# A change to a kernel

A Trainium2 kernel in raw Bass. Each change is traced through the code before it is run; then its result is given, and at the end why.

## The inputs

From the reference program:

~~~python
D_MODEL = 1024
BATCH = 1
SEQ = 1024
DEPTH = 1
ATTN_HEADS = 16
ATTN_KV_HEADS = 4
ATTN_HEAD_DIM = 64
ATTN_GROUPS = ATTN_HEADS // ATTN_KV_HEADS
ATTN_WIDTH = ATTN_HEADS * ATTN_HEAD_DIM
ATTN_KV_WIDTH = ATTN_KV_HEADS * ATTN_HEAD_DIM
WINDOW = 128
ATTN_BLOCK = 128
MLSTM_HEADS = 8
MLSTM_QK_DIM = 64
MLSTM_V_DIM = 128
MLSTM_QK_WIDTH = MLSTM_HEADS * MLSTM_QK_DIM
MLSTM_V_WIDTH = MLSTM_HEADS * MLSTM_V_DIM
MLSTM_CHUNK = 64
CONV_WIDTH = 4
FORGET_BIAS_LO = 3.0
FORGET_BIAS_HI = 6.0
M_INIT = -1e30
RMS_EPS = 1e-6
SPLIT_SIZES = (ATTN_WIDTH, ATTN_KV_WIDTH, ATTN_KV_WIDTH, ATTN_WIDTH,
               MLSTM_QK_WIDTH, MLSTM_QK_WIDTH, MLSTM_V_WIDTH, MLSTM_HEADS, MLSTM_HEADS,
               MLSTM_V_WIDTH, MLSTM_V_WIDTH, D_MODEL, D_MODEL)
SPLIT_IDX = tuple(sum(SPLIT_SIZES[:i + 1]) for i in range(len(SPLIT_SIZES) - 1))
PROJ_WIDTH = sum(SPLIT_SIZES)
F_GATE_OFFSET = sum(SPLIT_SIZES[:8])
kernel_name = 'hybrid_swa_sink_mlstm_gated_merge'
def setup_inputs(seed: int = 0) -> dict:
    key = jax.random.key(seed)
    ks = jax.random.split(key, 12)
    nrm = jax.random.normal
    x = nrm(ks[0], (BATCH, SEQ, D_MODEL), jnp.float32)
    norm_w = 1.0 + 0.02 * nrm(ks[1], (DEPTH, D_MODEL), jnp.float32)
    w_in = nrm(ks[2], (DEPTH, D_MODEL, PROJ_WIDTH), jnp.float32) * (D_MODEL ** -0.5)
    b_in = 0.01 * nrm(ks[3], (DEPTH, PROJ_WIDTH), jnp.float32)
    b_in = b_in.at[:, F_GATE_OFFSET:F_GATE_OFFSET + MLSTM_HEADS].add(
        jnp.linspace(FORGET_BIAS_LO, FORGET_BIAS_HI, MLSTM_HEADS, dtype=jnp.float32))
    attn_sinks = 0.5 * nrm(ks[4], (DEPTH, ATTN_HEADS), jnp.float32)
    conv_w = nrm(ks[5], (DEPTH, CONV_WIDTH, 2 * MLSTM_QK_WIDTH), jnp.float32) * (CONV_WIDTH ** -0.5)
    conv_b = 0.01 * nrm(ks[6], (DEPTH, 2 * MLSTM_QK_WIDTH), jnp.float32)
    mlstm_norm_w = 1.0 + 0.02 * nrm(ks[7], (DEPTH, MLSTM_V_WIDTH), jnp.float32)
    w_branch_attn = nrm(ks[8], (DEPTH, ATTN_WIDTH, D_MODEL), jnp.float32) * (ATTN_WIDTH ** -0.5)
    w_branch_mlstm = nrm(ks[9], (DEPTH, MLSTM_V_WIDTH, D_MODEL), jnp.float32) * (MLSTM_V_WIDTH ** -0.5)
    w_out = nrm(ks[10], (DEPTH, D_MODEL, D_MODEL), jnp.float32) * (D_MODEL ** -0.5)
    final_norm_w = 1.0 + 0.02 * nrm(ks[11], (D_MODEL,), jnp.float32)
    return {'x': x, 'norm_w': norm_w, 'w_in': w_in, 'b_in': b_in, 'attn_sinks': attn_sinks,
            'conv_w': conv_w, 'conv_b': conv_b, 'mlstm_norm_w': mlstm_norm_w,
            'w_branch_attn': w_branch_attn, 'w_branch_mlstm': w_branch_mlstm,
            'w_out': w_out, 'final_norm_w': final_norm_w}
def setup_inputs(seed=0):
    import zlib
    import numpy as np
    out = dict(_drawn_inputs(seed))
    spreads = {}
    factors = {'norm_w': 6.757,
     'attn_sinks': 200.0,
     'conv_b': 64.0,
     'mlstm_norm_w': 110.849,
     'final_norm_w': 22.621}
    for name, (base, spread) in spreads.items():
        noise = np.random.default_rng([zlib.crc32(name.encode()), seed]).standard_normal(out[name].shape)
        drawn = base * np.exp(spread * noise) if base else spread * noise
        out[name] = __import__('jax').numpy.asarray(drawn.astype(out[name].dtype))
    for name, factor in factors.items():
        out[name] = (out[name] * factor).astype(out[name].dtype)
    return out
~~~

## The kernel

This version passes the check below. Parts that the changes do not touch are left out, as marked.

~~~python
import concourse.bass as bass
from concourse import mybir
from contextlib import ExitStack
F32 = mybir.dt.float32
F32R = mybir.dt.float32r
BF16 = mybir.dt.bfloat16
I8 = mybir.dt.int8
ALU = mybir.AluOpType
ACT = mybir.ActivationFunctionType
AXX = mybir.AxisListType.X
ds = bass.ds
P = 128
D = 1024
T = 1024
KT = D // P
# ... lines 16 to 18 left out
MH, MK, MV = 8, 64, 128
PAIRS = MH // 2
EPS = 1e-6
NEG = -1e30
BANK = 512
KB = 1024
# ... lines 25 to 30 left out
TERMS = 3
MMS = 2 * KT * TERMS
KH = KT // 2
PRODUCT = KH * TERMS
PAIR = 7 * PRODUCT
WPAIRS = 32
BPAIRS = KT // 2
SPAIRS = WPAIRS + BPAIRS
ROWS_OF = ((3, 4), (1, 2), (0, 5), (6, 7))
# ... lines 40 to 58 left out
def final(i, count):
    return isinstance(i, int) and i == count - 1
# ... lines 61 to 69 left out
def build(nc, x, norm_w, w_in, b_in, sinks, conv_w, conv_b, mnorm_w, wba, wbm, w_out, fnorm_w, out):
    ctx = ExitStack()
    with ctx:
# ... lines 73 to 76 left out
        W_AT = H_AT + 112 * KB
        EV_AT = W_AT + 34 * KB
# ... lines 79 to 82 left out
        def sb(name, shape, dt=F32):
            size = 4 if dt in (F32, F32R) else 2 if dt == BF16 else 1
            for n in shape[1:]:
                size *= n
            offset = kept[0]
            kept[0] += (size + 31) // 32 * 32
            return at(name, offset, shape, dt)
# ... lines 90 to 93 left out
        h22, s1, s4 = h_block("h22", 4), h_block("s1", 5), h_block("s4", 6)
# ... lines 95 to 105 left out
        BLOCKS = (h11, s2, h12, s3, h22, s1, s4)
        u_raw = [h_full(f"u_raw{n}", n, 1) for n in range(7)]
# ... lines 108 to 113 left out
        w11 = at("w11", W_AT, [P, KH, P])
        w21 = at("w21", W_AT + 2 * KB, [P, KH, P])
        w12 = at("w12", W_AT + 4 * KB, [P, KH, P])
        w22 = at("w22", W_AT + 6 * KB, [P, KH, P])
        t1 = at("t1", W_AT + 8 * KB, [P, KH, P])
        t2 = at("t2", W_AT + 10 * KB, [P, KH, P])
        t4 = at("t4", W_AT + 12 * KB, [P, KH, P])
# ... lines 121 to 123 left out
        ring2, ring3, ring4 = ring(2, 14), ring(3, 18), ring(4, 22)
        ring0, ring1 = ring(0, 26), ring(1, 30)
# ... lines 126 to 135 left out
        ev = at("ev", EV_AT, [P, 2, T])
# ... lines 137 to 192 left out
        rstd = sb("rstd", [P, 2 * NB])
# ... lines 194 to 197 left out
        neg_max = sb("neg_max", [P, GR])
        sink_in = sb("sink_in", [P, GR])
        sink_exp = sb("sink_exp", [P, GR])
        row_sum = sb("row_sum", [P, GR])
        row_inv = sb("row_inv", [P, GR])
        tok_gate = sb("tok_gate", [P, NB, 4, 2])
        pair_decay = sb("pair_decay", [P, NB])
        pair_norm = sb("pair_norm", [P, 2])
# ... lines 206 to 211 stand in the diff
        BANKS = [[0, 2, 4, 5, 6, 7, 1, 3], [4, 5, 1, 3, 6, 7, 4, 5]]
        FRESH = 6
        X = [4, 5, 6, 7]
        UM_POOL = 3
# ... lines 216 to 218 left out
        scr_k = nc.dram_tensor("k_scratch", [KV, HD, T], F32).ap()
        scr_v = nc.dram_tensor("v_scratch", [KV, P, NB, HD], F32).ap()
        scr_c = nc.dram_tensor("c_scratch", [MH, T], F32).ap()
        scr_if = nc.dram_tensor("gates_scratch", [2, MH, T], F32).ap()
        scr_end = nc.dram_tensor("ends_scratch", [2, MH * NB, 1], F32).ap()
        scr_before = nc.dram_tensor("before_scratch", [MH, NB], F32).ap()
        scr_decay = nc.dram_tensor("decay_scratch", [MH * NB, 1], F32).ap()
# ... lines 226 to 231 stand in the diff
        scr_g = nc.dram_tensor("gm_scratch", [KT, P, T], F32).ap()
        params_in = sem("params_in")
# ... lines 234 to 251 left out
        s_hi = sem("s_hi")
# ... lines 253 to 263 left out
        w11_in = sem("w11_in")
        w21_in = sem("w21_in")
        w12_in = sem("w12_in")
        w22_in = sem("w22_in")
        sum_made = sem("sum_made")
        w1_hi = sem("w1_hi")
        w2_hi = sem("w2_hi")
        w3_hi = sem("w3_hi")
        w4_hi = sem("w4_hi")
        w5_hi = sem("w5_hi")
        w6_hi = sem("w6_hi")
        w7_hi = sem("w7_hi")
        w1_ready = sem("w1_ready")
        w2_ready = sem("w2_ready")
        w3_ready = sem("w3_ready")
        w4_ready = sem("w4_ready")
        w5_ready = sem("w5_ready")
        w6_ready = sem("w6_ready")
        w7_ready = sem("w7_ready")
        p1_done = sem("p1_done")
# ... lines 284 to 331 left out
        m_var = sem("m_var")
        m_root = sem("m_root")
# ... lines 334 to 342 left out
        us_made = sem("us_made")
        us_out = sem("us_out")
        u_in = [sem(f"u_in{n}") for n in range(7)]
        u_hi = sem("u_hi")
        u_split = sem("u_split")
# ... lines 348 to 367 left out
        passed = sem("passed")
# ... lines 369 to 371 left out
        def token_half(h):
            return slice(h * BANK, (h + 1) * BANK)
# ... lines 374 to 387 left out
        def roots(o, tiles):
            first = 0 if o % 2 else 4
# ... lines 390 to 408 left out
        TURNED = X[3]
# ... lines 410 to 429 left out
        w_cols = w_in.rearrange("(k p) n -> p k n", p=P)
        wba_cols = wba.rearrange("(k p) n -> p k n", p=P)
# ... lines 432 to 436 left out
        def _(sp):
            for t in range(4):
                sp.dma_start(xs[:, t, :], x_rows[:, t, :]).then_inc(x_in[t], 16)
            sp.dma_start(w_raw[0][:], w_cols[:, :, K0:K0 + P]).then_inc(w_in_sem[0], 16)
# ... lines 441 to 443 left out
            sp.dma_start(w_raw[GATES][:, :, 0:8], w_cols[:, :, MI0:MF0]).then_inc(w_in_sem[GATES], 16)
            sp.dma_start(w_raw[GATES][:, :, 32:40], w_cols[:, :, MF0:MO0]).then_inc(w_in_sem[GATES], 16)
# ... lines 446 to 448 left out
            for t, c in ((2, K0 + P), (3, V0), (4, V0 + P)):
                sp.wait_ge(w_split, t - 1)
                sp.dma_start(w_raw[slot(t)][:], w_cols[:, :, c:c + P]).then_inc(w_in_sem[slot(t)], 16)
            sp.wait_ge(w_split, 4)
            sp.dma_start(w12[:], w_cols[:, 0:KH, Q0 + P:Q0 + 2 * P]).then_inc(w12_in, 16)
            sp.dma_start(w22[:], w_cols[:, KH:KT, Q0 + P:Q0 + 2 * P]).then_inc(w22_in, 16)
# ... lines 455 to 461 left out
            sp.dma_start(w11[:], w_cols[:, 0:KH, Q0:Q0 + P]).then_inc(w11_in, 16)
            sp.dma_start(w21[:], w_cols[:, KH:KT, Q0:Q0 + P]).then_inc(w21_in, 16)
# ... lines 464 to 467 left out
            sp.dma_start(chunk_ends[:], scr_end.rearrange("e (h c) a -> h e (c a)", c=NB)).then_inc(g_moved, 16)
            sp.wait_ge(g_scan, 2)
# ... lines 470 to 494 stand in the diff
                if not later(g):
                    sp.wait_ge(g_scan, 3)
# ... lines 497 to 510 left out
            def mlstm_weights(p):
# ... lines 512 to 519 left out
                sp.sem_inc(passed, 1)
                for j in range(2):
                    sp.dma_start(ev[:, j, :], scr_u[ds(p + KH * j, 1)].rearrange("a p n -> p (a n)")).then_inc(us_in, 16)
                pair_weights(i + 3, GM0 + 2 * P * p, GM0 + P + 2 * P * p)
# ... lines 524 to 532 stand in the diff
                    src = scr_u[KH * rows:KH * rows + KH, :, token_half(half)]
# ... lines 534 to 545 stand in the diff
            for a in range(1, BPAIRS):
                branch_weights(a)
            def second_branch_weights(t):
                sp.dma_start(w_raw[slot(t)][:], wbm_cols[:, :, (t - BM) * P:(t - BM + 1) * P]).then_inc(w_in_sem[slot(t)], 16)
            def u_block(n):
                sp.dma_start(UM_f[:, n, 1], scr_m[2 * n:2 * n + 2].rearrange("a p n -> p a n")).then_inc(u_in[n], 16)
            sp.wait_ge(mu_out, 16 * PAIRS)
            sp.wait_ge(w3_ready, SPAIRS)
# ... lines 554 to 558 left out
            def weights(t0, tiles):
                cols = [c if isinstance(c, int) else sp.snap(c) for _, _, c in tiles]
                need = [n if isinstance(n, int) else sp.snap(n) for n in (t0 + j - 1 for j, _, _ in tiles)]
                for (j, src, _), c, n in zip(tiles, cols, need):
                    sp.wait_ge(w_split, n)
                    sp.sem_inc(passed, 1)
                    s = slot(BM + j)
                    sp.dma_start(w_raw[s][:], src[:, :, ds(c, P)]).then_inc(w_in_sem[s], 16)
            def output_weights(blocks):
                for half, dst in blocks:
                    first = BANK if dst in (f_o21, f_o22) else 0
                    sp.dma_start(dst[:], wo_rows[:, KH * half:KH * half + KH, first:first + BANK]).then_inc(wo_in, 16)
# ... lines 571 to 620 left out
        def _(pool):
# ... lines 622 to 650 left out
            def add(dst, a, b, op=ALU.add):
                return nc.gpsimd.tensor_tensor(flat(dst), flat(a), flat(b), op)
            def low(raw_or_sum, ring_slot):
                hi, lo = ring_slot
                return nc.gpsimd.tensor_tensor(flat(lo[:]), flat(raw_or_sum[:]), flat(hi[:]).bitcast(F32), ALU.subtract)
            pool.wait_ge(first_w_hi, 1)
            for part, made in ((slice(0, KH), first_w_lo), (slice(KH, KT), w_split)):
                nc.gpsimd.tensor_tensor(flat(w_lo[0][:, part, :]), flat(w_raw[0][:, part, :]),
                                        flat(w_hi[0][:, part, :]).bitcast(F32), ALU.subtract).then_inc(made, 1)
# ... lines 660 to 666 left out
            def sums(i, hook=None):
                pool.drain()
                pool.wait_ge(w11_in, 16 * i + 16)
                pool.wait_ge(w12_in, 16 * i + 16)
                add(t1[:], w12[:], w11[:], ALU.subtract).then_inc(sum_made, 1)
                pool.drain()
                pool.wait_ge(w22_in, 16 * i + 16)
                add(t2[:], w22[:], t1[:], ALU.subtract).then_inc(sum_made, 1)
                add(w12[:], w22[:], w12[:], ALU.subtract).then_inc(sum_made, 1)
                if hook is not None:
                    hook()
                if later(i):
                    pool.wait_ge(w1_hi, i + 1)
                    low(w11, ring0).then_inc(w1_ready, 1)
                pool.wait_ge(w6_hi, i + 1)
                low(t2, ring1).then_inc(w6_ready, 1)
                pool.wait_ge(w21_in, 16 * i + 16)
                add(t4[:], w21[:], t2[:], ALU.subtract).then_inc(sum_made, 1)
            pool.wait_ge(w1_hi, 1)
# ... lines 686 to 708 stand in the diff
                nc.gpsimd.tensor_tensor(a22, a21, a22, ALU.add)
                nc.gpsimd.tensor_tensor(a21, a11, a21, ALU.subtract)
                pool.drain()
                nc.gpsimd.tensor_tensor(a11, a22, a11, ALU.subtract)
# ... lines 713 to 735 stand in the diff
            def split_tiles(i):
                for j in range(2):
# ... lines 738 to 741 left out
            with pool.Fori(1, KT // 2) as i:
# ... lines 743 to 750 left out
            o_sum(o_t1, 0, 1, 0, 0, 0, every).then_inc(sum_made, 1)
            pool.wait_ge(w1_hi, SPAIRS + 1)
            sub(o_ring[0][1][:], merged_part(0, 0, 0), o_ring[0][0][:].bitcast(F32)).then_inc(w1_ready, 1)
# ... lines 754 to 760 left out
            o_sum(o_t2, 1, 1, None, o_t1, 0, late).then_inc(sum_made, 1)
            o_sum(o_t3, 1, 1, 0, 1, 0, late).then_inc(sum_made, 1)
            pool.drain()
            o_sum(o_t4, 1, 0, None, o_t2, 0, late).then_inc(sum_made, 1)
            pool.wait_ge(w6_hi, SPAIRS + 1)
            sub(o_ring[1][1][:], o_t2[:], o_ring[1][0][:].bitcast(F32)).then_inc(w6_ready, 1)
            pool.wait_ge(merged_rest, 1)
            for o in range(1, OPAIRS):
                i = SPAIRS + o
                pool.wait_ge(w7_ready, i)
                o_sum(o_t3, 1, 1, 0, 1, o, every).then_inc(sum_made, 1)
# ... lines 772 to 787 left out
        def _(pe):
# ... lines 789 to 903 left out
            def product_7(i, lo, hi, third):
                if lo == 0:
                    pe.wait_ge(w7_ready, i + 1)
# ... lines 907 to 913 left out
            def product_4(i, lo, hi, third):
                if lo == 0:
                    pe.wait_ge(w4_ready, i + 1)
                    pe.wait_ge(a_copied if third is None else b_out, i + 1)
# ... lines 918 to 920 left out
            def product_5(i, lo, hi, third):
                if lo == 0:
                    pe.wait_ge(w5_ready, i + 1)
                    pe.wait_ge(b_out if third is None else c11_out, i + 1)
# ... lines 925 to 927 left out
            def product_3(i, lo, hi, third):
                if lo == 0:
                    pe.wait_ge(w3_ready, i + 1)
                    pe.wait_ge(c11_out if third is None else c_out, i + 1)
                mm = terms(product_bank(6, third), ring4, s4, lo, hi)
                if hi == PRODUCT:
                    mm.then_inc(p3_done, 1)
            ORDER = (product_1, product_6, product_2, product_7, product_4, product_5, product_3)
            def pairs(i0, lo, hi, thirds=False, blocks=None):
# ... lines 937 to 947 stand in the diff
            pe.wait_ge(s_ready, 3)
            pairs(0, PRODUCT, 2 * PRODUCT)
# ... lines 950 to 955 left out
            def scores(n):
                for j in range(2):
                    for half in range(2):
                        first = n * P if n == 0 else (n - 1) * P + 64 * half
# ... lines 960 to 968 left out
            def attention_step(g):
                i0 = 1 + 3 * g
# ... lines 971 to 1035 left out
            def mlstm_step(p):
                i0 = 13 + 5 * p
# ... lines 1038 to 1123 left out
            def branch(t, s, part, first=None, freed=False, highs=None):
                pe.wait_ge(w_split, t + 1)
                pe.wait_ge(tile_out, t - 1)
                for m in range(MMS):
# ... lines 1128 to 1145 left out
                    if first and term == (1 if highs else 0) and b == 0:
                        first(k)
                    w = (w_hi, w_hi, w_lo)[term][s]
                    mm = nc.tensor.matmul(ps[:, 2 * s + b, :], w[:, k, :], part(k)[(0, 1, 0)[term]][:, token_half(b)],
                                          start=starts, stop=stops)
                    if freed and b == 1 and term == TERMS - 1 and k in (1, 3, 5):
                        mm.then_inc(um_free, 1)
                mm.then_inc(tile_done, 1)
            def um_landed(k):
# ... lines 1155 to 1163 stand in the diff
                branch(BM + 2 * i, 1, um_part, None if later(i) else um_landed, highs=None if later(i) else um_high)
                if not later(i):
                    pe.wait_ge(c12_out, SPAIRS)
                branch(BM + 1 + 2 * i, 0, um_part, None, final(i, KT // 2))
            ended(pe, KT // 2, branch_m_step)
            def output_pair(o):
                i = SPAIRS + o
                bank_a, bank_b, bank_c, bank_d = O_BANKS[o % 2]
                def w2_rest():
                    pe.wait_ge(w2_ready, i + 2)
                pe.wait_ge(w1_ready, i + 1)
# ... lines 1175 to 1180 left out
                terms(bank_a, o_ring[0], o11, 0, PRODUCT).then_inc(p1_done, 1)
                if o == 0:
                    pe.wait_ge(w2_ready, i + 1)
                    terms(bank_c, o_ring[2], o12, 0, PRODUCT, late=w2_rest).then_inc(p2_done, 1)
                pe.wait_ge(w6_ready, i + 1)
                terms(bank_b, o_ring[1], o_s2, 0, PRODUCT).then_inc(p6_done, 1)
                if o:
                    pe.wait_ge(w2_ready, i + 2)
                    terms(bank_c, o_ring[2], o12, 0, PRODUCT).then_inc(p2_done, 1)
                pe.wait_ge(w4_ready, i + 1)
# ... lines 1191 to 1194 left out
                pe.wait_ge(w7_ready, i + 1)
# ... lines 1196 to 1198 left out
                pe.wait_ge(w5_ready, i + 1)
# ... lines 1200 to 1217 left out
        def _(act):
# ... lines 1219 to 1370 left out
            def attention_step(g):
                i0 = 1 + 3 * g
# ... lines 1373 to 1416 left out
                for n in range(NB + 3):
# ... lines 1418 to 1449 left out
                    if n == (7 if final(g, KV) else 9):
                        act.wait_ge(u_half, g + 1)
                        act.dma_start(scr_u[ds(2 * g, 2)].rearrange("a p n -> p a n")[:, :, token_half(0)],
                                      silu_z[:, :, token_half(0)]).then_inc(u_half_out, 16)
# ... lines 1454 to 1457 left out
                act.dma_start(scr_u[ds(2 * g, 2)].rearrange("a p n -> p a n")[:, :, token_half(1)],
                              silu_z[:, :, token_half(1)]).then_inc(u_out, 16)
                retire(3 * PAIR)
            ended(act, KV, attention_step)
            def load_c_rows(p):
                act.drain()
                for j in range(2):
                    act.dma_start(c_rows[j][:], scr_c[ds(2 * p + j, 1)].rearrange("a n -> (a n)").partition_broadcast(P))\
# ... lines 1466 to 1468 left out
            def mlstm_step(p):
                i0 = 13 + 5 * p
                last = final(p, PAIRS)
# ... lines 1472 to 1478 stand in the diff
                            act.wait_ge(gm_out, 16 * p)
                        else:
                            act.wait_ge(ga_out, 16 * KV)
                    after(q, i0, ev_part(0, 0))
                def after_mz(q):
# ... lines 1484 to 1488 left out
                    after(q, i0 + 1, mz_dest(0, 0))
                def after_o(q):
                    if q == 0:
                        act.wait_ge(m_conv, 2 * (p + 1))
                    after(q, i0 + 2, raw_part(0, 0))
                def after_gm(q):
                    if q == 0:
                        act.drain()
# ... lines 1497 to 1509 stand in the diff
                        act.wait_ge(mz_used, 6 * (p + 1))
                    after(q, i0 + 4, raw_part(0, 0))
# ... lines 1512 to 1524 left out
                def tanh_z(m):
                    j, h = m % 2, m // 2
                    if m == 0:
                        act.drain()
                        act.wait_ge(c12_out, i0 + 2)
# ... lines 1530 to 1533 left out
                def first_tap(j, dst):
                    A(dst[:], raw[:, j, 3:T + 3], ACT.Identity, scale=par[:, ds(R_CONVW + 8 * 3 + 4 * j + p, 1)],
                      bias=par[:, ds(R_CONVB + 4 * j + p, 1)]).then_inc(m_tap, 1)
# ... lines 1537 to 1540 left out
                act.wait_ge(c21_out, i0)
                first_tap(0, conv_q)
                act.wait_ge(c12_out, i0)
# ... lines 1544 to 1552 left out
                if later(p):
                    act.dma_start(scr_m[ds(2 * p - 2, 2)].rearrange("a p n -> p a n"), mz[:]).then_inc(mu_out, 16)
# ... lines 1555 to 1573 left out
                        ins = A(junk[:], v1[:, c, j, 0:MV], ACT.Square, scale=den_inv[:, c, j:j + 1],
                                accum_out=sumsq[:, 2 * c + j:2 * c + j + 1])
                    return ins
# ... lines 1577 to 1583 stand in the diff
                        place_v(1)
                    if c > 1:
                        m = c - 1
                        act.wait_ge(m_prod, 8 * p + c)
                        act.wait_ge(m_state, 8 * p + m)
                        for j in range(2):
                            ins = A(inter[:, j, :], inter_ps(slice(0, P), j), ACT.Copy, scale=tok_gate[:, m, 1, j:j + 1])
# ... lines 1591 to 1605 left out
                        if c in z_chunks:
                            tanh_z(z_chunks.index(c))
# ... lines 1608 to 1618 stand in the diff
                act.dma_start(scr_g[ds(2 * p, 2)].rearrange("a p n -> p a n"), ev[:]).then_inc(gm_out, 16)
            def block_high(n):
                act.wait_ge(u_in[n], 16)
                A(BLOCKS[n][0][:], u_raw[n][:], ACT.Copy).then_inc(u_hi, 1)
            ended(act, PAIRS, mlstm_step)
            act.wait_ge(ga_out, 16 * KV)
            def gate_row(j, stored, k):
                act.dma_start(ev[:, j, :], stored[ds(k, 1)].rearrange("a p n -> p (a n)")).then_inc(gate_in[j], 16)
            def gate_tanh_of(j, n):
                act.wait_ge(gate_in[j], 16 * n)
                A(ev[:, j, :], ev[:, j, :], ACT.Tanh, scale=0.5).then_inc(gate_tanh, 1)
            def first_high(t):
                s = slot(t)
                act.wait_ge(w_in_sem[s], landed(t))
                A(w_hi[s][:], w_raw[s][:], ACT.Copy).then_inc(first_w_hi, 1)
            for a in range(BPAIRS):
                i, last = WPAIRS + a, a == BPAIRS - 1
                for q in range(7):
                    if q == 0 and a == 0:
                        act.wait_ge(m_prod, NB * PAIRS)
                    if q == 0 and a == 1:
                        act.wait_ge(mz_used, 6 * PAIRS)
# ... lines 1641 to 1650 stand in the diff
                        else:
                            act.wait_ge(a_gated, 2 * a)
                        for j in range(2):
                            gate_row(j, scr_a, ROWS_OF[a][j])
                    if q == 1 and a == 2:
                        act.wait_ge(mu_ready, PAIRS)
                        act.dma_start(scr_m[KT - 2:KT].rearrange("a p n -> p a n"), mz[:]).then_inc(mu_out, 16)
                    if q == 4 and last:
                        act.wait_ge(w6_ready, SPAIRS)
                        act.wait_ge(w5_ready, SPAIRS)
                        first_high(BM)
                        for k in range(KT):
                            act.wait_ge(u_in[k // 2], 32)
                            A(um_part(k)[0], um_full(k), ACT.Copy).then_inc(u_hi, 1)
# ... lines 1665 to 1673 left out
            def output_high(hi, f):
                A(hi[:], f[:], ACT.Copy).then_inc(wo_hi_ready, 1)
            for n in range(KT):
# ... lines 1677 to 1684 left out
                if n == 1:
                    act.wait_ge(mu_out, 16 * PAIRS)
# ... lines 1687 to 1834 left out
        def _(dve):
# ... lines 1836 to 1960 left out
            def attention_step(g):
                i0 = 1 + 3 * g
# ... lines 1963 to 2018 left out
                def select(n):
# ... lines 2020 to 2022 left out
                    src = ps[:, TURNED, :].rearrange("p (h n) -> p h n", n=P)
# ... lines 2024 to 2036 left out
                for n in range(NB + 3):
# ... lines 2038 to 2058 left out
                    if n == (6 if final(g, KV) else 8):
# ... lines 2060 to 2063 left out
                        dve.sem_inc(u_half, 1)
# ... lines 2065 to 2071 left out
            def mlstm_step(p):
                i0 = 13 + 5 * p
# ... lines 2074 to 2084 left out
                def after_mz(q):
# ... lines 2086 to 2089 left out
                            dve.wait_ge(scores_done, NB * KV)
                    after(q, i0 + 1, (R_MZ + 2 * p, R_MZ + 2 * p + 1), mz_dest)
                def after_o(q):
# ... lines 2093 to 2105 stand in the diff
                    for q in range(done[0], position // PRODUCT):
                        if q < 7:
                            after_v(q)
# ... lines 2109 to 2153 left out
                def branch_sums():
                    dve.wait_ge(us_in, 32 * (p + 1))
                    dve.sem_inc(passed, 1)
                    a11, a21, a12, a22 = [ev[:, j, token_half(h)] for j in range(2) for h in range(2)]
                    V.tensor_tensor(a22, a21, a22, ALU.add)
                    V.tensor_tensor(a21, a11, a21, ALU.subtract)
                    dve.drain()
# ... lines 2161 to 2166 stand in the diff
                    h_c = v1[:, c].rearrange("p j n -> p (j n)")
                    if c:
                        dve.wait_ge(m_inter, 7 * p + c)
                    if c < NB - 1:
                        first, second = [state_ps(slice(0, P), half) for half in range(2)]
                        if c == 0:
                            V.tensor_copy(state[:], first)
# ... lines 2174 to 2189 left out
                for c in range(NB + 1):
# ... lines 2191 to 2202 left out
                        ins.then_inc(m_sT, 1)
                    if c:
# ... lines 2205 to 2210 stand in the diff
                            silu_z_part(z_chunks.index(c))
                            dve.drain()
# ... lines 2213 to 2216 left out
                V.tensor_scalar(rstd[:], sumsq[:], 1.0 / MV, EPS, ALU.mult, ALU.add).then_inc(m_var, 1)
# ... lines 2218 to 2225 left out
            def normalised_h(p):
                dve.wait_ge(m_root, p + 1)
# ... lines 2228 to 2232 left out
                V.tensor_tensor(hv, hv, rstd[:].unsqueeze(2).to_broadcast([P, 2 * NB, MV]), ALU.mult).then_inc(m_h, 1)
# ... lines 2234 to 2241 left out
            def gated_z(p, j):
                dve.wait_ge(o_tanh, 2 * p + j + 1)
                V.scalar_tensor_tensor(mz[:, j, :], raw[:, j, 3:], 1.0, mz[:, j, :], ALU.add, ALU.mult)\
# ... lines 2245 to 2253 stand in the diff
                dve.wait_ge(gate_tanh, 2 * a + j + 1)
# ... lines 2255 to 2261 stand in the diff
                for q in range(7):
# ... lines 2263 to 2271 stand in the diff
                            normalised_h(PAIRS - 1)
                    elif q in (1, 2):
                        gated_a(a - 1, q - 1)
                    if a == 1 and q == 4:
                        gated_h(PAIRS - 1)
# ... lines 2277 to 2286 left out
            def first_low_2(part):
                V.tensor_tensor(o_ring[2][1][:, part, :], merged_part(1, 0, 0)[:, part, :],
                                o_ring[2][0][:, part, :].bitcast(F32), ALU.subtract).then_inc(w2_ready, 1)
            for n in range(KT):
                i, j = divmod(n, 2)
                last = n == KT - 1
                if n == 1:
                    dve.wait_ge(wo_in, 16 * 4)
                    V.tensor_tensor(f_s1[:], f_o21[:], f_o22[:], ALU.add).then_inc(wo_sum, 1)
                    V.tensor_tensor(f_s3[:], f_o11[:], f_o21[:], ALU.subtract).then_inc(wo_sum, 1)
# ... lines 2297 to 2300 left out
                if n == 4:
                    dve.wait_ge(wo_stored, 16 * 3)
                    V.tensor_tensor(f_s4[:], f_o12[:], f_s2[:], ALU.subtract).then_inc(wo_sum, 1)
# ... lines 2304 to 2474 left out
~~~

## The check

Each version is built for the chip and then run in the instruction-level simulator with its race detector on. The run must end, and the outputs must be finite and agree with the reference within bounds. A version can fail by a data race, a semaphore race, a deadlock, NaN or inf, wrong values, a read of memory that it has not written, or a refusal by the build. The simulator fills memory that was never written with NaN and refuses most reads of bytes that still belong to an earlier tile.

## Change 1, to the kernel above

~~~diff
--- before.py
+++ after.py
@@ -206,6 +206,7 @@
         den = sb("den", [P, 2])
         den_inv = sb("den_inv", [P, NB, 2])
         gate_T = sb("gate_T", [P, 4, MH, NB])
+        us_hi = sb("us_hi", [P, BANK], F32R)
         x_early = at("x_early", kept[0], [P, T])
         c_rows = [sb("c_rows0", [P, T]), at("c_rows1", M_AT + 16416, [P, T])]
         ps = ctx.enter_context(nc.psum_tensor("ps", [P, 8, BANK], F32))
@@ -226,6 +227,7 @@
         scr_u = nc.dram_tensor("u_scratch", [KT, P, T], F32).ap()
         scr_m = nc.dram_tensor("m_scratch", [KT, P, T], F32).ap()
         scr_us = nc.dram_tensor("u_sums_scratch", [2, 2, KH, P, BANK], F32).ap()
+        scr_uh = nc.dram_tensor("u_sum_high_scratch", [KH, P, BANK], F32).ap()
         scr_s = nc.dram_tensor("s_scratch", [2, P, KH, BANK], F32).ap()
         scr_split = nc.dram_tensor("s_split_scratch", [2, 2, P, KH, BANK], F32).ap()
         scr_a = nc.dram_tensor("ga_scratch", [KT, P, T], F32).ap()
@@ -470,25 +472,23 @@
             sp.dma_start(scr_before[:, :], m_before[:, :]).then_inc(g_moved, 16)
             sp.wait_ge(g_moved, BEFORE_STORED)
             sp.dma_start(before_rc[:, :], scr_before.rearrange("h (c a) -> (h c) a", a=1)).then_inc(g_moved, 16)
-            def pair_weights(i, n1, n2, first=False, src=w_cols, between=None):
+            def pair_weights(i, n1, n2, first=False):
                 n = i if isinstance(i, int) else sp.snap(i)
                 c1, c2 = [c if isinstance(c, int) else sp.snap(c) for c in (n1, n2)]
                 sp.wait_ge(w1_ready, n)
                 if first:
                     sp.wait_ge(sum_made, 1)
                 sp.sem_inc(passed, 1)
-                sp.dma_start(w11[:], src[:, 0:KH, ds(c1, P)]).then_inc(w11_in, 16)
+                sp.dma_start(w11[:], w_cols[:, 0:KH, ds(c1, P)]).then_inc(w11_in, 16)
                 sp.wait_ge(w2_ready, n)
                 sp.sem_inc(passed, 1)
-                sp.dma_start(w21[:], src[:, KH:KT, ds(c1, P)]).then_inc(w21_in, 16)
-                if between is not None:
-                    between()
+                sp.dma_start(w21[:], w_cols[:, KH:KT, ds(c1, P)]).then_inc(w21_in, 16)
                 sp.wait_ge(w7_ready, n)
                 sp.sem_inc(passed, 1)
-                sp.dma_start(w12[:], src[:, 0:KH, ds(c2, P)]).then_inc(w12_in, 16)
+                sp.dma_start(w12[:], w_cols[:, 0:KH, ds(c2, P)]).then_inc(w12_in, 16)
                 sp.wait_ge(w3_ready, n)
                 sp.sem_inc(passed, 1)
-                sp.dma_start(w22[:], src[:, KH:KT, ds(c2, P)]).then_inc(w22_in, 16)
+                sp.dma_start(w22[:], w_cols[:, KH:KT, ds(c2, P)]).then_inc(w22_in, 16)
             def attention_weights(g):
                 i = 1 + 3 * g
                 pair_weights(i, Z0 + 2 * P * g, Z0 + P + 2 * P * g, first=not later(g))
@@ -524,9 +524,25 @@
                 if not final(p, PAIRS):
                     pair_weights(i + 4, MQ0 + P + P * p, MK0 + P + P * p)
             ended(sp, PAIRS, mlstm_weights)
-            def branch_weights(a, between=None):
-                n1, n2 = ROWS_OF[a]
-                pair_weights(WPAIRS + a, n1 * P, n2 * P, src=wba_cols, between=between)
+            def branch_weights(a):
+                n, (n1, n2) = WPAIRS + a, ROWS_OF[a]
+                first, second = slice(n1 * P, (n1 + 1) * P), slice(n2 * P, (n2 + 1) * P)
+                def lower_left():
+                    sp.dma_start(w21[:], wba_cols[:, KH:KT, first]).then_inc(w21_in, 16)
+                sp.wait_ge(w1_ready, n)
+                sp.dma_start(w11[:], wba_cols[:, 0:KH, first]).then_inc(w11_in, 16)
+                if a == 0:
+                    sp.wait_ge(w2_ready, n)
+                    lower_left()
+                    sp.wait_ge(p1_done, WPAIRS)
+                    tokens_block(0)
+                sp.wait_ge(w7_ready, n)
+                sp.dma_start(w12[:], wba_cols[:, 0:KH, second]).then_inc(w12_in, 16)
+                if a:
+                    sp.wait_ge(sum_made, 4 * n)
+                    lower_left()
+                sp.wait_ge(w3_ready, n)
+                sp.dma_start(w22[:], wba_cols[:, KH:KT, second]).then_inc(w22_in, 16)
             def tokens_block(n):
                 if n in (0, 2, 4):
                     half, rows = ((0, 0), None, (0, 1), None, (1, 1))[n]
@@ -534,12 +550,11 @@
                 else:
                     j, h = {1: (0, 0), 3: (0, 1), 5: (1, 1), 6: (1, 0)}[n]
                     src = scr_us[j, h]
+                if n == 6:
+                    sp.dma_start(s4[0][:].bitcast(F32), scr_uh.rearrange("k p n -> p k n")).then_inc(u_in[n], 16)
                 sp.dma_start(u_raw[n][:], src.rearrange("k p n -> p k n")).then_inc(u_in[n], 16)
-            def first_block():
-                sp.wait_ge(p1_done, WPAIRS)
-                tokens_block(0)
-            branch_weights(0, first_block)
-            sp.wait_ge(us_out, 16 * PAIRS)
+            branch_weights(0)
+            sp.wait_ge(us_out, 32 * PAIRS)
             for n, done in ((1, p6_done), (2, p2_done), (3, p7_done), (4, p4_done), (5, p5_done), (6, p3_done)):
                 sp.wait_ge(done, WPAIRS)
                 tokens_block(n)
@@ -686,23 +701,44 @@
             low(w11, ring0).then_inc(w1_ready, 1)
             pool.wait_ge(tile_done, 4)
             sums(0)
-            def weights_of_pair(i, new_tokens=False, hook=None):
+            def weights_of_pair(i, hook=None):
                 pool.wait_ge(w2_hi, i + 1)
                 low(w21, ring2).then_inc(w2_ready, 1)
                 pool.wait_ge(w7_hi, i + 1)
                 low(w12, ring3).then_inc(w7_ready, 1)
-                if not new_tokens:
-                    pool.wait_ge(w3_hi, i + 1)
-                    low(w22, ring4).then_inc(w3_ready, 1)
+                pool.wait_ge(w3_hi, i + 1)
+                low(w22, ring4).then_inc(w3_ready, 1)
                 pool.wait_ge(w4_hi, i + 1)
                 low(t4, ring0).then_inc(w4_ready, 1)
-                if new_tokens:
-                    pool.wait_ge(w3_hi, i + 1)
-                    low(w22, ring4).then_inc(w3_ready, 1)
                 pool.wait_ge(w5_hi, i + 1)
                 low(t1, ring1).then_inc(w5_ready, 1)
-                if not final(i, SPAIRS):
+                if i is not WPAIRS - 1:
                     sums(i + 1, hook)
+            def first_of_branch_pair(i):
+                pool.drain()
+                pool.wait_ge(w11_in, 16 * i + 16)
+                pool.wait_ge(w12_in, 16 * i + 16)
+                add(t1[:], w12[:], w11[:], ALU.subtract).then_inc(sum_made, 1)
+                pool.wait_ge(w1_hi, i + 1)
+                low(w11, ring0).then_inc(w1_ready, 1)
+                pool.drain()
+                pool.wait_ge(w22_in, 16 * i + 16)
+                add(t2[:], w22[:], t1[:], ALU.subtract).then_inc(sum_made, 1)
+                pool.wait_ge(w6_hi, i + 1)
+                low(t2, ring1).then_inc(w6_ready, 1)
+                add(w12[:], w22[:], w12[:], ALU.subtract).then_inc(sum_made, 1)
+            def rest_of_branch_pair(i):
+                pool.wait_ge(w2_hi, i + 1)
+                low(w21, ring2).then_inc(w2_ready, 1)
+                pool.wait_ge(w7_hi, i + 1)
+                low(w12, ring3).then_inc(w7_ready, 1)
+                add(t4[:], w21[:], t2[:], ALU.subtract).then_inc(sum_made, 1)
+                pool.wait_ge(w4_hi, i + 1)
+                low(t4, ring0).then_inc(w4_ready, 1)
+                pool.wait_ge(w5_hi, i + 1)
+                low(t1, ring1).then_inc(w5_ready, 1)
+                pool.wait_ge(w3_hi, i + 1)
+                low(w22, ring4).then_inc(w3_ready, 1)
             def last_branch_sums():
                 pool.wait_ge(us_in, 32 * PAIRS)
                 a11, a21, a12, a22 = [ev[:, j, token_half(h)] for j in range(2) for h in range(2)]
@@ -713,23 +749,24 @@
                 pool.drain()
                 nc.gpsimd.tensor_tensor(a12, a12, a11, ALU.subtract).then_inc(us_made, 1)
             weights_of_pair(0)
-            with pool.Fori(1, WPAIRS - 2) as i:
+            with pool.Fori(1, WPAIRS - 3) as i:
                 weights_of_pair(i)
-            weights_of_pair(WPAIRS - 2, hook=last_branch_sums)
+            weights_of_pair(WPAIRS - 3, hook=last_branch_sums)
+            weights_of_pair(WPAIRS - 2)
             weights_of_pair(WPAIRS - 1)
-            weights_of_pair(WPAIRS, new_tokens=True)
-            for i in range(WPAIRS + 1, SPAIRS):
-                weights_of_pair(i)
+            for i in range(WPAIRS, SPAIRS):
+                first_of_branch_pair(i)
+                rest_of_branch_pair(i)
             for j in range(2):
                 s = slot(BM + j)
                 if j == 0:
                     pool.wait_ge(p2_done, SPAIRS)
                 if j == 1:
-                    pool.wait_ge(u_hi, 7 + UM_POOL + 1)
-                    pool.wait_ge(u_split, 8 + 2)
+                    pool.wait_ge(u_hi, 6 + UM_POOL + 1)
+                    pool.wait_ge(u_split, 6 + 2)
                     nc.gpsimd.tensor_tensor(um_part(UM_POOL)[1], um_full(UM_POOL), um_part(UM_POOL)[0].bitcast(F32),
                                             ALU.subtract).then_inc(um_3_ready, 1)
-                    pool.wait_ge(u_split, 8 + KT - 1)
+                    pool.wait_ge(u_split, 6 + KT - 1)
                 pool.wait_ge(first_w_hi, j + 2)
                 nc.gpsimd.tensor_tensor(flat(w_lo[s][:]), flat(w_raw[s][:]), flat(w_hi[s][:]).bitcast(F32), ALU.subtract)\
                     .then_inc(w_split, 1)
@@ -937,11 +974,10 @@
                 for q in range(lo // PRODUCT, (hi + PRODUCT - 1) // PRODUCT):
                     a, b = max(lo - q * PRODUCT, 0), min(hi - q * PRODUCT, PRODUCT)
                     if blocks is not None:
-                        pe.wait_ge(blocks, q + 1)
-                        if q == 6:
-                            ORDER[q](i0, 0, PRODUCT - TERMS, None)
-                            pe.wait_ge(blocks, q + 2)
-                            a = PRODUCT - TERMS
+                        if q < 6:
+                            pe.wait_ge(blocks, q + 1)
+                        else:
+                            pe.wait_ge(u_in[q], 32)
                     if a < b:
                         ORDER[q % 7](i0 + q // 7, a, b, q // 7 if thirds else None)
             pairs(0, 0, PRODUCT)
@@ -1155,9 +1191,9 @@
                 if k == UM_POOL:
                     pe.wait_ge(um_3_ready, 1)
                 else:
-                    pe.wait_ge(u_split, 8 + (k + 1 if k < UM_POOL else k))
+                    pe.wait_ge(u_split, 6 + (k + 1 if k < UM_POOL else k))
             def um_high(k):
-                pe.wait_ge(u_hi, 7 + k + 1)
+                pe.wait_ge(u_hi, 6 + k + 1)
             def branch_m_step(i):
                 if not later(i):
                     pe.wait_ge(c22_out, SPAIRS)
@@ -1472,7 +1508,8 @@
                 count = 4 if last else 5
                 z_chunks = (3, 4, 5, 7) if last else (2, 3, 4, 5)
                 done = [0]
-                us_chunk = 7 if last else 3
+                us_chunk = 4 if last else 3
+                us_store = 6 if last else 4
                 def after_v(q):
                     if q == 0:
                         if later(p):
@@ -1497,13 +1534,11 @@
                         act.wait_ge(c12_out, i0 + 3)
                         for j in range(2):
                             A(raw[:, j, 3:], raw[:, j, 3:], ACT.Tanh, scale=0.5).then_inc(o_tanh, 1)
-                        act.wait_ge(us_out, 16 * (p + 1))
+                        act.wait_ge(us_out, 32 * (p + 1))
                     after(q, i0 + 3, ev_part(0, 0))
-                    if last and q == 1:
-                        block_high(0)
-                        block_high(1)
-                    if last and q >= 4:
-                        block_high(q - 2)
+                    if last:
+                        for n in {1: (0,), 4: (1,), 5: (2, 3), 6: (4,)}.get(q, ()):
+                            block_high(n)
                 def after_next(q):
                     if q == 0:
                         store_gm(p)
@@ -1577,7 +1612,13 @@
                 for c in range(NB + 1):
                     retire(chunk_at(count, c, 0))
                     if c == us_chunk:
-                        act.wait_ge(us_made, p + 1)
+                        act.wait_ge(us_made, 2 * p + 1)
+                        act.sem_inc(passed, 1)
+                        A(us_hi[:], ev[:, 1, token_half(0)], ACT.Copy).then_inc(s_hi, 1)
+                    if c == us_store:
+                        act.drain()
+                        act.wait_ge(us_made, 2 * p + 2)
+                        act.dma_start(scr_uh[ds(p, 1)].rearrange("a p n -> p (a n)"), us_hi[:].bitcast(F32)).then_inc(us_out, 16)
                         act.dma_start(scr_us[:, :, ds(p, 1)].rearrange("j h a p n -> p (j h) (a n)"),
                                       ev[:].rearrange("p j (h n) -> p (j h) n", h=2)).then_inc(us_out, 16)
                     if c == 0:
@@ -1608,11 +1649,14 @@
                 retire(chunks_end(count))
                 sum_squares(NB - 1).then_inc(m_sumsq, 1)
                 retire(chunks_end(count) + 20)
-                act.wait_ge(m_var, p + 1)
-                A(rstd[:], rstd[:], ACT.Sqrt).then_inc(m_root, 1)
+                if not last:
+                    head_roots(p)
                 retire(count * PAIR)
                 if not last:
                     act.wait_ge(mu_ready, p + 1)
+            def head_roots(p):
+                act.wait_ge(m_var, p + 1)
+                A(rstd[:], rstd[:], ACT.Sqrt).then_inc(m_root, 1)
             def store_gm(p):
                 act.drain()
                 act.wait_ge(c12_out, 13 + 5 * p + 4)
@@ -1641,10 +1685,11 @@
                     if q == 0 and a == 3:
                         act.wait_ge(m_h_turned, PAIRS)
                     after(q, i, a_part(a)(0, 0), last)
-                    if a == 0 and q in (0, 1):
-                        block_high(5 + q)
+                    if a == 0 and q == 0:
+                        block_high(5)
                     if a == 0 and q == 2:
                         store_gm(PAIRS - 1)
+                        head_roots(PAIRS - 1)
                     if q == 3 and not last:
                         if a == 0:
                             act.wait_ge(gm_out, 16 * PAIRS)
@@ -2093,13 +2138,9 @@
                     after(q, i0 + 2, (R_O + 2 * p, R_O + 2 * p + 1), raw_part)
                 def after_gm(q):
                     after(q, i0 + 3, (R_GM + 2 * p, R_GM + 2 * p + 1), ev_part)
-                    if last and q in (2, 3):
-                        block_low(q - 2)
-                    if last and q == 5:
-                        block_low(2)
-                    if last and q == 6:
-                        block_low(3)
-                        block_low(4)
+                    if last:
+                        for n in {2: (0,), 5: (1,), 6: (2, 3)}.get(q, ()):
+                            block_low(n)
                 def after_next(q):
                     after(q, i0 + 4, (R_MQ + 1 + p, R_MK + 1 + p), raw_part)
                 def retire(position):
@@ -2161,6 +2202,11 @@
                     V.tensor_tensor(a11, a22, a11, ALU.subtract)
                     dve.drain()
                     V.tensor_tensor(a12, a12, a11, ALU.subtract).then_inc(us_made, 1)
+                def branch_sum_low():
+                    dve.wait_ge(s_hi, 4 + p + 1)
+                    dve.sem_inc(passed, 1)
+                    part = ev[:, 1, token_half(0)]
+                    V.tensor_tensor(part.bitcast(F32R), part, us_hi[:].bitcast(F32), ALU.subtract).then_inc(us_made, 1)
                 def advance(c):
                     dve.wait_ge(m_prod, 8 * p + c + 1)
                     num = ps[:, X[2], 0:2 * (MV + 1)]
@@ -2205,6 +2251,8 @@
                         denominators(c - 1)
                     if c == 2 and not last:
                         branch_sums()
+                    if c == (5 if last else 3):
+                        branch_sum_low()
                     if c < NB:
                         retire(chunk_at(count, c, 1))
                         if c in z_chunks:
@@ -2245,9 +2293,7 @@
                     .then_inc(mz_used, 1)
             def block_low(n):
                 dve.wait_ge(u_hi, n + 1)
-                for part in (slice(0, KH - 1), slice(KH - 1, KH)) if n == 6 else (slice(0, KH),):
-                    V.tensor_tensor(BLOCKS[n][1][:, part, :], u_raw[n][:, part, :], BLOCKS[n][0][:, part, :].bitcast(F32),
-                                    ALU.subtract).then_inc(u_split, 1)
+                V.tensor_tensor(BLOCKS[n][1][:], u_raw[n][:], BLOCKS[n][0][:].bitcast(F32), ALU.subtract).then_inc(u_split, 1)
             ended(dve, PAIRS, mlstm_step)
             def gated_a(a, j):
                 n = ROWS_OF[a][j]
@@ -2255,7 +2301,7 @@
                 V.scalar_tensor_tensor(merged[:, n, :], ev[:, j, :], 1.0, merged[:, n, :], ALU.add, ALU.mult)\
                     .then_inc(a_gated, 1)
             def second_low(k):
-                dve.wait_ge(u_hi, 7 + k + 1)
+                dve.wait_ge(u_hi, 6 + k + 1)
                 V.tensor_tensor(um_part(k)[1], um_full(k), um_part(k)[0].bitcast(F32), ALU.subtract).then_inc(u_split, 1)
             for a in range(BPAIRS):
                 i, last = WPAIRS + a, a == BPAIRS - 1
@@ -2263,9 +2309,8 @@
                     after(q, i, (None, None), a_part(a))
                     if a == 0:
                         if q == 1:
+                            block_low(4)
                             block_low(5)
-                        if q == 2:
-                            block_low(6)
                         if q in (4, 5):
                             gated_z(PAIRS - 1, q - 4)
                         if q == 6:
~~~

### Trace

1. Inventory, in diff order.
- New `us_hi` [P, 512] F32R, 2048 bytes per partition; new DRAM `scr_uh`.
- SP: `pair_weights` loses `src` and `between`; `branch_weights` is written out (w21 gated by `sum_made` for a > 0); `tokens_block(6)` also loads `s4[0]`; `us_out` waits become 32 per step.
- Pool: the hook moves from `sums(31)` to `sums(30)`; branch pairs get `first_of_branch_pair` and `rest_of_branch_pair`; constants 7/8 become 6.
- PE: block 6 waits `u_in[6]` at 32; the `um` constants change.
- ACT: `us_chunk`, `us_store`, `us_hi` copy, two stores, fewer `block_high` calls, `head_roots` moved.
- DVE: `block_low` spacing, `branch_sum_low`, no split for n = 6.

2. Is block 6 complete without `block_high(6)` and `block_low(6)`? `ORDER[6]` is `product_3`, which reads `s4`, and `BLOCKS[6]` is `s4`. The high half comes from `scr_uh`, the low half from `scr_us[1, 0]` into `u_raw[6]`. The stored source is `ev[:, 1, token_half(0)]`, so j = 1, h = 0 matches `6: (1, 0)`. ACT writes `us_hi` from it, then DVE subtracts in place, so `scr_us[1, 0]` holds the low part. `u_raw` is `h_full(f"u_raw{n}", n, 1)`, and for other blocks `block_low` replaces the raw data with `BLOCKS[n][1]`. The address helper is left out, but index 1 names the low half. Both DMAs follow `p3_done >= 32`, so the old s4 reads have ended.

3. Can `u_in[6]` at 32 be met early or by another load? Two DMAs give 16 each, and PE waits for the full 32. The Trainium skill (DMA page) says only the full count proves landing; 32 is the full count of both. `u_block(n)` uses the semaphores that `u_in[k // 2]` reads, 0 to 3 for k up to 7, so index 6 is not reused.

4. `us_made` by hand. Step p = 0: `branch_sums` gives 1, ACT waits 1, copies, `s_hi` rises; DVE waits `s_hi >= 5`, gives 2; ACT waits 2 and stores. p = 3: Pool's hook gives 7, ACT waits 7 at c = 4; DVE waits 8 on `s_hi` at c = 5 and gives `us_made` 8; ACT waits 8 at c = 6. The base of 4 rests on early `s_hi` increments that are left out; four sums s1 to s4 fit it. `us_out` reaches 32(p+1), 128 at the end, matching `32 * PAIRS`.

5. Is there a cycle between DVE and ACT? For p < 3, DVE makes the sums at c = 2 and waits for ACT at c = 3. ACT at c = 3 needs only the c = 2 sums before its copy, directly after its retire; its wait for the low part comes at c = 4. Some of DVE's retire lines before c = 3 are left out. On the last step the waits are at 4, 5, 6 in turn. No printed line closes a ring.

6. Does `after_gm` wait for a store that ACT has not issued? At q = 0 it needs `us_out >= 32(p+1)`. On the last step the old store stood at chunk 7 and preceded this wait in ACT's order; chunk 6 is earlier still. For other steps chunk 4 of a five-pair step replaces 3; `chunk_at` is left out, but a four-pair step reached chunk 7 before three pairs retired, so chunk 4 of five pairs is well inside.

7. Reuse of `us_hi`: the next ACT copy waits for a later `us_made`, after DVE's read; the earlier DMA read ended before ACT passed `us_out` in `after_gm`. `act.drain()` and `us_made` 2p+2 precede the DMA, so its data is written. Every operand is SBUF and legal for ACT and DVE.

8. Can Pool's earlier hook hang? `Fori(1, 29)` runs 1 to 28, then 29, 30, 31 are explicit, and `sums(30, hook)` runs inside 29. It waits `us_in >= 128`; SP issues the ev load before `pair_weights(31)`, and no printed line makes that load need pair 30's lows. Its other waits are left out. The old order needs ev loaded by DVE at c = 2 in other steps, so an early load is normal. `i is not WPAIRS - 1` is false only for int 31, a cached small int.

9. Pool's new order for n = 32: t1, low w11, t2, low t2, w12, then low w21, low w12, t4, low t4, low t1, low w22. Does `sum_made` keep its meaning? t1 = 4n+1, t2 = 4n+2, w12 = 4n+3, t4 = 4n+4: same sequence as `sums`. `low(w21)` comes before t4's read of w21, so `w2_ready` no longer frees w21. For a > 0 SP waits `sum_made >= 4 * n`: for n = 33 that is 132, t4 of pair 32. For a = 0, pair 31 is still old order, t4 before `low(w21)`, and `w2_ready >= 32` serves.

10. t1 reads w11 before `low(w11)`, which alone signals SP. Each Q7 core takes its shares in order, so all cores finishing the later instruction have finished t1. t4's w21 read has no own wait; `w2_hi` follows ACT's read of landed w21. t2's read of t1 has a drain; `low(t2)` follows `w6_hi`; w12's low follows `w7_hi`, which follows the sum.

11. `w3_ready` is now last and `w5_ready` earlier. ACT on the last pair waits only `w6_ready` and `w5_ready` before `first_high(BM)`; could `low(w22)` still be running? `first_high` also waits `w_in_sem`, whose load SP issues after `w3_ready >= 36` by the printed order. The wait on `w3_ready` now covers every Pool low. ACT's high order is in left-out lines; t4 needs only the w1, w6, w2 and w7 highs, which the product order puts first.

12. Token blocks: ACT highs 0; 1; 2, 3; 4 at q = 1, 4, 5, 6, then 5 at q = 0 of pair 32. DVE lows 0; 1; 2, 3 at q = 2, 5, 6, then 4, 5 at q = 1. PE's product index 4 needs `u_split` 5, which depends only on products 0 and 1 of that pair. Totals are 6 and 6, so `um_high` 6+k+1 and Pool's 6+7 = 13 agree.

13. `head_roots(3)` runs at a = 0, q = 2; DVE's `normalised_h(3)` waits for it at q = 6. `store_gm` stands at the same scope. The SBUF total is not formable; growth is 2 KiB.

14. Forecast: no printed line fails. The riskiest access is the w21 reload against Pool's later t4 read, closed by `sp.wait_ge(sum_made, 4 * n)`. What remains is the unseen `s_hi` base, chunk positions and space. A pass is expected.

Verdict before the run: it passes the check (chance of passing: 79 in 100).

### Result

The version read memory that it had not written, or went out of bounds.

~~~text
RuntimeError: Attempt to read data for sbuf tensor s4_lo_62 (id: 19) accessed memory that's potentially conflicting with
  - u_raw6_88 (line 82, 
~~~

## Trying a fix

The message says that a read through `s4_lo_62` met bytes that potentially conflict with `u_raw6_88`; it is cut after "line 82, ". Line 82 belongs to the `u_raw6` entry. `tokens_block(6)` loads `scr_us[1, 0]` into `u_raw[6]`, and `product_3` then reads `s4`, whose low half likely overlays it. Before the change, `block_low(6)` read `u_raw[6]` and wrote `BLOCKS[6][1]`, so the low half had a writer under its own name. The change removes that split and leaves the DMA through `u_raw[6]` as the last writer. Trace step 2 matched the bytes but not the owner. A repair can write the ready low half through `s4[1]`, as its new neighbour does for `s4[0]`. Mending the load keeps the saved split; other blocks still need raw data. No other printed load has this slip.

~~~diff
--- before.py
+++ after.py
@@ -553,5 +553,6 @@
                 if n == 6:
                     sp.dma_start(s4[0][:].bitcast(F32), scr_uh.rearrange("k p n -> p k n")).then_inc(u_in[n], 16)
-                sp.dma_start(u_raw[n][:], src.rearrange("k p n -> p k n")).then_inc(u_in[n], 16)
+                dst = s4[1][:].bitcast(F32) if n == 6 else u_raw[n][:]
+                sp.dma_start(dst, src.rearrange("k p n -> p k n")).then_inc(u_in[n], 16)
             branch_weights(0)
             sp.wait_ge(us_out, 32 * PAIRS)
~~~

The low half is now written and read under one tensor, so the reported conflict should go. The source, the 16 increments, the wait for 32 and the order after `p3_done` stay as they were, and no space is added. The bitcast keeps both sides F32, as for `s4[0]`. What remains is a fault after this read that the first one hid, such as the new Pool order or the counts based on 6. A pass is likelier. Chance of passing: 83 in 100.

The patched version passed the check.

The run bears out the ownership reading: with the low half written as `s4[1]`, the check ends in a pass. Destination bytes and layout are likely unchanged, a point that rests on left-out helper bodies, so the patch most likely only quiets the check. It adds no wait and keeps all of the change. The run proves no hunk alone, and the patched version was not run on a chip.

## Why change 1 failed

The rule comes from the check: most reads of bytes that still belong to an earlier tile are refused. It goes by the tensor through which the bytes were last written, so neither a matching address nor a full semaphore count satisfies it. In the passing kernel the write to `BLOCKS[n][1]` inside `block_low` protected block 6.

On a chip. There are no tensor names. `h_full(f"u_raw{n}", n, 1)` and `h_block("s4", 6)` likely give the same address and layout, in which case only the checker objects. Their bodies are not printed, and this was not run on a chip.

The trace in hindsight. Step 2 went wrong. It reached the right place and noted that "index 1 names the low half", then treated a shared address as enough. It never asked under which name the bytes had last been written.

The printed code showed the difference. The same hunk loads the high half as `s4[0][:].bitcast(F32)`, under its own name, but the low half as `u_raw[n][:]`. Blocks 0 to 5 keep their engine write through `BLOCKS[n][1]`.

In step 14 "no printed line fails" was false for the same reason: the load through `u_raw[n][:]` is printed. The step also ranked the w21 reload as the riskiest access, although block 6 was the only block whose low half had lost the engine write made under its own name. The semaphore counts of steps 3, 4 and 12 stand: 32 on `u_in[6]`, 128 on `us_out`, six highs and six lows. The patched version leaves these counts alone and passes.

To carry over. When a change removes an engine pass that rewrote overlaid bytes under the consumer's name, check that the remaining write, such as a DMA, goes through the tensor that the consumer reads, since this checker refuses most reads of bytes owned by another tensor even when the address matches.
